# A change to a kernel

A Trainium2 kernel in raw Bass. Each change is traced through the code before it is run; then its result is given, and at the end why.

## The inputs

From the reference program:

~~~python
D_MODEL = 1024
BATCH = 1
SEQ = 512
DEPTH = 2
N_HEADS = 16
HEAD_DIM = 64
A_HEADS = 8
B_HEADS = 8
MOBA_BLOCK = 256
MOBA_TOPK = 3
MOBA_Q_CHUNK = 64
IDX_HEADS = 16
IDX_DIM = 64
DSA_TOPK_MAX = 256
DSA_Q_CHUNK = 128
DILATED_PATTERNS = ((128, 1), (512, 4), (2048, 16))
REL_BUCKETS = 32
REL_MAX_DIST = 128
D_FF = 2816
CONV_WIDTH = 3
RMS_EPS = 1e-6
DEPTH_2 = 1
CTX_LEN = 256
GRID_W = 64
BRANCH_WIDTH = 512
N_BRANCH = 3
A_KV_HEADS = 2
WINDOW = 128
B_KV_HEADS = 2
C_HEADS = 4
C_DK = 128
C_DV = 128
CHUNK = 64
BLOCK = 128
CONV_W = 3
ROPE_THETA = 10000.0
AXIS_ROPE_DIM = HEAD_DIM // 2
N_MOD = 6
EPS = 1e-6
NEG_BIG = -1e30
PROJ_SIZES = (A_HEADS * HEAD_DIM, A_KV_HEADS * HEAD_DIM, A_KV_HEADS * HEAD_DIM,
              B_HEADS * HEAD_DIM, B_KV_HEADS * HEAD_DIM, B_KV_HEADS * HEAD_DIM,
              C_HEADS * C_DK, C_HEADS * C_DK, C_HEADS * C_DK, C_HEADS * C_DV, C_HEADS * C_DV,
              N_BRANCH * D_MODEL)
PROJ_WIDTH = sum(PROJ_SIZES)
def setup_inputs(seed=0):
    out = dict(first_inputs(seed))
    for name, value in second_inputs(seed + 1).items():
        if name != "x":
            out[name + "_2"] = value
    return out
def setup_inputs(seed=0):
    import zlib
    import numpy as np
    out = dict(_drawn_inputs(seed))
    spreads = {}
    factors = {'idx_k_norm': 4.696,
     'attn_norm': 2.96,
     'final_norm': 2.809,
     'ctx_2': 4.4,
     'b_mod_2': 2.826,
     'norm_mix_2': 7.284,
     'norm_ffn_2': 9.971,
     'sink_a_2': 8.0,
     'qn_b_2': 8.0,
     'kn_b_2': 8.0,
     'gn_c_2': 8.0,
     'b_dw_2': 23.633}
    for name, (base, spread) in spreads.items():
        noise = np.random.default_rng([zlib.crc32(name.encode()), seed]).standard_normal(out[name].shape)
        drawn = base * np.exp(spread * noise) if base else spread * noise
        out[name] = jnp.asarray(drawn.astype(out[name].dtype))
    for name, factor in factors.items():
        out[name] = (out[name] * factor).astype(out[name].dtype)
    return out
~~~

## The kernel

This version passes the check below. Parts that the changes do not touch are left out, as marked.

~~~python
import math
from contextlib import ExitStack
import numpy as np
import concourse.bass as bass
from concourse import mybir
F = mybir.dt.float32
R = mybir.dt.float32r
U8 = mybir.dt.uint8
ALU = mybir.AluOpType
ACT = mybir.ActivationFunctionType
AX = mybir.AxisListType
S = 512
# ... lines 13 to 83 left out
    def up(self, step, by=1):
        self.n += by
        self.value[step] = self.n
        return self.sem, by
    def at(self, step):
        return self.sem, 0 if self.counting else self.value[step]
# ... lines 90 to 97 left out
        self.do, self.seen = do, {}
    def wait_ge(self, sem, value):
        if self.seen.get(id(sem), 0) < value:
            self.do.wait_ge(sem, value)
            self.seen[id(sem)] = value
# ... lines 103 to 106 left out
def build_in(nc, t, out, ctx):
    signals = []
    def signal(name):
        signals.append(Signal(ctx.enter_context(nc.semaphore(name))))
        return signals[-1]
# ... lines 112 to 115 left out
    def sb(name, shape, dt=F, at=None):
        n = int(np.prod(shape[1:])) * (1 if dt == U8 else 4)
        n = (n + 63) // 64 * 64
        if at is None:
            off = top[0]
            top[0] += n
        else:
            off = at
        assert off + n <= nc.sbuf_usable_end, (name, off + n)
        return nc.alloc_sbuf_tensor_at(name, list(shape), dt, offset=off)
    psum = ctx.enter_context(nc.psum_tensor("psum", [128, 4096], F))
    ps = [psum[:, i * 1024:i * 1024 + 1024] for i in range(4)]
    bank = [psum[:, i * 512:i * 512 + 512] for i in range(8)]
# ... lines 129 to 132 left out
    def in_blocks(x):
        return x.rearrange("p (i n) -> p i n", n=128)
    def turned(x):
        return x.rearrange("p (i n) -> p i n", n=128)[:, :, ::-1]
# ... lines 137 to 156 left out
    den = sb("den", [128, 16, 4])
# ... lines 158 to 165 left out
    Pr = sb("Pr", [128, 2, 2, S])
    PT = sb("PT", [128, 2, 4, S])
    mix_at = top[0]
    mixH = sb("mixH", [128, 8, S], R)
    mixL = sb("mixL", [128, 8, S], R)
# ... lines 171 to 173 left out
    kiT = Sp[:, 1, :]
    wiR = sb("wiR", [128, 4, 16])
# ... lines 176 to 182 stand in the diff
    gL = sb("gL", [128, HALF, S], R)
    cv = [sb(f"cv{i}", [128, S]) for i in range(2)]
# ... lines 185 to 195 left out
    wHx, wLx = [[sb(f"w{x}x{i}", [128, D], R, at=mark1 + (HALF * S * 4, 0)[i == 2] + 6144 + 4096 * (2 * (i % 2) + (x == "L")))
                 for i in range(3)] for x in "HL"]
# ... lines 198 to 213 left out
    nothing = sb("nothing", [128, 1])
    top[0] = hc_at + 16384
    SP = sb("SP", [128, 2, 2, 769])
# ... lines 217 to 242 left out
    kd = [sb("kd0", [128, 640]), kd1]
# ... lines 244 to 272 left out
        both = x[:, a:a + 2 * step].rearrange("p (u m) -> p u m", u=2)[:, :, 0:S]
# ... lines 274 to 280 left out
        both = PS[:, b_ - 1:b_ - 1 + 2 * 769].rearrange("p (u m) -> p u m", u=2)[:, :, 0:S:2 * b_]
# ... lines 282 to 302 left out
    d_ctx, d_band, d_lm, d_out = (signal(f"d_{x}") for x in ("ctx", "band", "lm", "out"))
    d_rope, d_park, d_back = several("d_rope", 2), signal("d_park"), several("d_back", 4)
    w_hi, w_lo, gemm = signal("w_hi"), signal("w_lo"), signal("gemm")
    ev_a, ev_v = signal("ev_a"), signal("ev_v")
    eps_s, x_s, sq_s, ss_v, ss_p, tot = (signal(x) for x in ("eps_s", "x_s", "sq_s", "ss_v", "ss_p", "tot"))
# ... lines 308 to 315 stand in the diff
    at_s, at_bz, at_i, at_m, at_x, at_r, at_p, at_t, at_c, at_pv, at_fh, at_low = (
        signal("at_" + x) for x in ("s", "bz", "i", "m", "x", "r", "p", "t", "c", "pv", "fh", "low"))
    ah_p = signal("ah_p")
    up_s, rt_mm, rt_c = signal("up_s"), signal("rt_mm"), signal("rt_c")
    cv_a, cv_v, sg_a, sg_p, gh_s, gl_s = (signal(x) for x in ("cv_a", "cv_v", "sg_a", "sg_p", "gh_s", "gl_s"))
    sg2, sgv = signal("sg2"), signal("sgv")
# ... lines 322 to 334 left out
        signal(x) for x in ("y_h", "y_lv", "y_lp", "m_g", "m_v", "m_p", "m_h", "m_l", "g_silu", "fin_s", "fin_g"))
    units = weight_units()
    at = {u: n for n, u in enumerate(units)}
# ... lines 338 to 361 left out
    def ac_high(ac, n):
        if n < len(units):
            ac.wait_ge(*d_raw[n % NR].at(n))
            if n in apart:
                ac.wait_ge(*gemm.at(at["wout", 0]))
            elif n >= NH:
                ac.wait_ge(*gemm.at(unit_before(n)))
            ac.do.activation(flat_of(wHb, n), flat_of(rawb, n), ACT.Copy).then_inc(*w_hi.up(n))
# ... lines 370 to 374 left out
    def pe_steps(pe, n, parts, group):
        H, L, kt = tiles_of(wHb, n), tiles_of(wLb, n), size(n)[0]
        if n:
            pe.wait_ge(*low_at(n))
        for k in range(kt):
            if n == 0 and k in (0, 4):
                pe.wait_ge(*(low_at(0) if k else half_lo.at(0)))
            for high, low, o, ready in parts:
                ready(k)
                pe.do.matmul(o, H[:, k, :], high(k), start=k == 0, stop=False)
                pe.do.matmul(o, H[:, k, :], low(k), start=False, stop=False)
                ins = pe.do.matmul(o, L[:, k, :], high(k), start=False, stop=k == kt - 1)
            if k == kt - 1:
                ins.then_inc(*gemm.up(n))
            if k % group == group - 1:
                yield
    def pe_unit(pe, n, *parts):
        for _ in pe_steps(pe, n, parts, size(n)[0]):
# ... lines 393 to 399 left out
    def h_part(pe, z, o):
        high, low, ready = norm_ready(pe, z, (hH, hL))
        return high, low, o, ready
    late = slice(128, S)
# ... lines 404 to 422 left out
    def ac_scale(ac, z, n, to=rs):
# ... lines 424 to 445 left out
        ins = pe.do.matmul(bank[7][:, tokens(t)], C("ones"), ssum[:, tokens(t)], start=True, stop=k == 7)
# ... lines 447 to 543 left out
    def ac_begin(ac):
        ac.wait_ge(*d_raw[0].at(0))
        ac.do.activation(flat_of(wHb, 0)[:, 0:512], flat_of(rawb, 0)[:, 0:512], ACT.Copy).then_inc(*half_hi.up(0))
        ac.do.activation(flat_of(wHb, 0)[:, 512:1024], flat_of(rawb, 0)[:, 512:1024], ACT.Copy).then_inc(*w_hi.up(0))
# ... lines 548 to 571 left out
    def ve_first_low(ve, high, low, a):
        ve.wait_ge(*high.at(0))
        ve.do.tensor_tensor(flat_of(wLb, 0)[:, a:a + 512], flat_of(rawb, 0)[:, a:a + 512],
                            flat_of(wHb, 0)[:, a:a + 512].bitcast(F), ALU.subtract).then_inc(*low.up(0))
# ... lines 576 to 582 left out
        def __init__(self, layer, u, name, index, kind, c, half=0):
# ... lines 584 to 587 left out
    def layer_units(layer):
        names = [("we", 0, "ki", 0)] + [("we", 1 + c, "qi", c) for c in range(8)] if layer == 0 else []
        for p in range(8):
            for i, kind in enumerate("qkv"):
                names.append(("we", 9 + (p // 4) * 12 + 4 * i + p % 4, kind, p) if layer == 0 else
                             ("wq1", 8 * i + p, kind, p))
        names += [(f"wo{layer}", 8 * half + m, "wo", m, half) for half in range(2) for m in range(8)]
        return [Unit(layer, u, *x) for u, x in enumerate(names)]
    fill = [layer_units(layer) for layer in range(2)]
    def qkv(layer, kind, p):
        return next(x for x in fill[layer] if x.kind == kind and x.c == p)
# ... lines 599 to 605 stand in the diff
        if x.kind == "wo":
            return x_s.at(((x.name, x.half), x.c))
        return ev_a.at(x.n)
    def layer_order(a):
        if a.layer == 1:
            out_ = [("ticks", 24)]
# ... lines 612 to 629 stand in the diff
                    next(ticks)
            elif what == "half":
# ... lines 632 to 640 stand in the diff
        for rest in (ticks, steps):
            for _ in rest:
                raise AssertionError("a layer's order is short")
    def pe_fill(pe, layer):
        def turn(x):
            pe.wait_ge(*ev_a.at(x.n))
            for i in range(4):
                ins = pe.do.transpose(x.bank[:, i * 128:i * 128 + 128], hf[x.c % 2][:, i * 128:i * 128 + 128], ident)
            ins.then_inc(*vt_mm.up((layer, x.c)))
        def mixed(half):
            def ready(k):
                pe.wait_ge(*at_low.at((attn[layer].key, 4 * half + k)))
            return lambda k: mixH[:, 4 * half + k, :], lambda k: mixL[:, 4 * half + k, :], ready
        for x in fill[layer]:
            if x.u >= (2 if layer else 4):
                pe.wait_ge(*evicted(fill[layer][x.u - 2]))
            elif layer == 1:
                pe.wait_ge(*up_s.at((0, 21, "g")))
            if x.kind == "wo":
                high, low, ready = mixed(x.half)
                part = (high, low, x.bank, ready)
            else:
                part = late_part(pe, x.bank) if x.kind == "qi" else h_part(pe, f"attn{layer}", x.bank)
            before_ = fill[layer][x.u - 1] if x.u else x
# ... lines 665 to 675 stand in the diff
                if i == 2 and layer and x.u == 2:
                    pe_factor(pe, 1)
                yield
    def ac_fill(ac, layer):
        def turn(x):
            ac.wait_ge(*vt_mm.at((layer, x.c)))
            if x.c >= 3:
                ac.wait_ge(*at_pv.at((attn[layer].key, x.c - 3)))
            ac.wait_ge(*rt_c.at(layer))
            for b in range(4):
                ins = ac.do.activation(vR[:, x.c % 3, b, :], x.bank[:, b * 128:b * 128 + 128], ACT.Identity,
                                       scale=rsT[:, b, 0:1])
            ins.then_inc(*vt_c.up((layer, x.c)))
        for x in fill[layer]:
            before_ = fill[layer][x.u - 1] if x.u else x
            for i in range(x.ticks):
                if i == (1 if x.kind == "wo" else 3) and before_.kind == "v":
                    turn(before_)
# ... lines 694 to 702 stand in the diff
                    ac_index_key(ac)
            elif x.kind == "v":
                ac.wait_ge(*gemm.at(x.n))
                if x.c >= 2:
                    ac.wait_ge(*vt_mm.at((layer, x.c - 2)))
                elif x.c == 0 and layer == 0:
                    ac.wait_ge(*ev_v.at((at["we", 0], "w")))
                ac.do.activation(hf[x.c % 2][:], x.bank, ACT.Copy).then_inc(*ev_a.up(x.n))
            ac_high(ac, x.n + 3)
            if x.kind == "wo" and x.half == 1:
                z = f"ffn{layer}"
                ac.wait_ge(*x_s.at(((x.name, 1), x.c)))
                if x.c == 0:
                    ac_last_total(ac, z)
                    ac.wait_ge(*gemm.at(qkv(layer, "v", 7).n))
# ... lines 718 to 720 left out
    def ve_fill(ve, layer):
        for x in fill[layer]:
            for i in range(x.ticks):
                if i == x.ticks // 2 and x.u:
                    ve_low(ve, fill[layer][x.u - 1].n + 3)
# ... lines 726 to 734 stand in the diff
                    ve_factor(ve, 0)
                elif x.c == 4:
                    ve_index_key(ve)
            elif x.kind in ("q", "k"):
                ve.wait_ge(*gemm.at(x.n))
                ve.wait_ge(*rs_s.at(f"attn{layer}"))
                if x.c >= 3:
                    ve.wait_ge(*at_s.at((attn[layer].key, 4 * (x.c - 3) + 2)))
                elif layer and x.u == 0:
                    ffn0_done(ve)
                if x.kind == "q":
                    ve.do.scalar_tensor_tensor(turned(qT[:, x.c % 3, :]), in_blocks(x.bank), -0.125, in_blocks(rs[:]),
                                               ALU.mult, ALU.mult).then_inc(*ev_v.up(x.n))
                else:
                    ve.do.tensor_tensor(kT[:, x.c % 3, :], x.bank, rs[:], ALU.mult).then_inc(*ev_v.up(x.n))
                if layer and x.kind == "k" and x.u == 1:
# ... lines 751 to 760 left out
    def sp_fill(sp, layer):
        for x in fill[layer]:
            for i in range(x.ticks):
                if i == x.ticks // 2 and x.u:
                    sp_raw(sp, fill[layer][x.u - 1].n + 6)
                if i < x.ticks - 1:
                    yield
            if x.u == len(fill[layer]) - 1:
                sp_raw(sp, x.n + 6)
# ... lines 770 to 777 stand in the diff
        pe.wait_ge(*ev_v.at((at["we", 0], "t")))
# ... lines 779 to 782 left out
        ins.then_inc(*ik_t.up(0))
    def ac_index_key(ac):
        ac.wait_ge(*ev_v.at((at["we", 0], "k2")))
        ac.wait_ge(*tot.at("attn0"))
        ac.do.activation(sq[0][:], kiT, ACT.Square).then_inc(*ik_sq.up(0))
        ac.wait_ge(*ik_mm.at(0))
# ... lines 789 to 794 stand in the diff
        ve.wait_ge(*rs_s.at("attn0"))
        ve.wait_ge(*gemm.at(k))
        ve.do.tensor_tensor(kiT[0:64, :], bank[0][0:64, :], rs[0:64, :], ALU.mult).then_inc(*ev_v.up((k, "k")))
        ve.do.tensor_tensor(kiT[64:128, :], bank[0][0:64, :], rs[0:64, :], ALU.mult).then_inc(*ev_v.up((k, "k2")))
        ve.do.scalar_tensor_tensor(hf[0][64:80, :], bank[0][64:80, :], 0.25, rs[64:80, :], ALU.mult,
                                   ALU.mult).then_inc(*ev_v.up((k, "w")))
        ve.wait_ge(*ev_v.at((k, "w")))
        ve.do.tensor_tensor(turned(wit[64:80, :]), in_blocks(hf[0][64:80, :]), in_blocks(rs[64:80, :]),
                            ALU.mult).then_inc(*ev_v.up((k, "t")))
    def ve_index_key(ve):
# ... lines 805 to 810 stand in the diff
    index_items += [(3, c) for c in range(8)]
# ... lines 812 to 817 left out
    def index_bank(n):
# ... lines 819 to 826 stand in the diff
            pe.wait_ge(*ik_w.at(0))
        elif n == 1:
            pe.wait_ge(*ik_ln.at(0))
            pe.wait_ge(*rt_c.at(0))
        else:
# ... lines 832 to 840 stand in the diff
        ac.wait_ge(*sc_mm.at(n))
        if n >= 2:
            ac.wait_ge(*sc_acc.at((n - 2, 1)))
        ac.do.activation(rl[:, n % 2, :, :W], ps[index_bank(n) // 2].rearrange("p (u n) -> p u n", u=2)[:, :, :W], ACT.Relu,
                         scale=0.125).then_inc(*sc_rl.up(n))
    def ve_index(ve, n):
        i, c, W = index_item(n)
        ve.wait_ge(*sc_rl.at(n))
        ve.wait_ge(*ik_w.at(0))
        for u in range(2):
            h = 2 * c + u
            w_ = wiR[:, i, h:h + 1]
            if h == 0:
                ve.do.tensor_scalar(sco[i][:], rl[:, n % 2, u, :W], w_, None, ALU.mult).then_inc(*sc_acc.up((n, u)))
# ... lines 855 to 863 left out
    def ve_keep(ve):
        for i in range(1, 4):
            ve.wait_ge(*tk_s.at((i, "c")))
            for r_ in range(KEEP // 8):
                if r_:
                    ve.wait_ge(*tk_s.at((i, r_ - 1, "r")))
                ve.do.max(m8[:], sco[i][:]).then_inc(*tk_s.up((i, r_, "m")))
                ve.wait_ge(*tk_s.at((i, r_, "m")))
                ve.do.match_replace(sco[i][:], m8[:], sco[i][:], LOW).then_inc(*tk_s.up((i, r_, "r")))
# ... lines 873 to 879 left out
    def wide_parts(s, u):
        g, _, i = wide_at(s)
# ... lines 882 to 901 left out
    def pe_wide_turn(pe, s, n):
# ... lines 903 to 905 left out
        else:
            pe.wait_ge(*ev_a.at(unit2("q", 0, 0)))
        pe.wait_ge(*at_p.at(("wide", s, 1)))
# ... lines 909 to 912 left out
    def pe_wide(pe):
        for s in range(wide_n + 2):
            if s < wide_n:
# ... lines 916 to 918 left out
                else:
                    pe.wait_ge(*ev_a.at(unit2("q", 0, 2)))
# ... lines 921 to 924 left out
                else:
                    pe.wait_ge(*ev_a.at((at["win", 4], "ctx")))
                for u, r in wide_issue(s):
                    blocks, at0, runs = wide_parts(s, u)
                    n_, r0 = sum(runs[:r]), 64 * u
# ... lines 930 to 936 left out
                ins.then_inc(*at_s.up(("wide", s)))
            if s >= 2:
                q = s - 2
                g, c, i = wide_at(q)
                if i == 0 and q:
# ... lines 942 to 948 stand in the diff
                for k in range(nb):
# ... lines 950 to 962 left out
    def ac_wide_turn(ac, s, n):
# ... lines 964 to 968 left out
        ac.do.activation(PU[:, 4 * n:4 * n + w_, :], bank[5 + k % 2][:, :128 * w_].rearrange("p (e n) -> p e n", n=128),
                         ACT.Copy).then_inc(*at_c.up(("wide", s, n)))
    def ac_wide(ac):
        for s in range(wide_n + 2):
            if s < wide_n:
                g, c, i = wide_at(s)
                lo, hi = g, 1 + wide_width(s)
                for u in range(2):
                    h = 8 * g + 2 * c + u
                    ac.wait_ge(*at_m.at(("wide", s, u)))
                    ac.do.activation(SP[:, s % 2, u, lo:hi], SP[:, s % 2, u, lo:hi], ACT.Exp, scale=-1.0,
                                     bias=mn[:, h:h + 1, i], accum_out=den[:, h:h + 1, i]).then_inc(*at_x.up(("wide", s, u)))
# ... lines 981 to 992 left out
            if s >= 2 and (s - 2) % 4 == 3:
                q = s - 2
                g, c, _ = wide_at(q)
# ... lines 996 to 999 left out
                ac.do.activation(mixed2[:, 4 * g + c, :], bank[7], ACT.Copy).then_inc(*at_fh.up(("wide", q // 4)))
            yield
    def ve_wide(ve):
        for s in range(wide_n + 2):
            if s < wide_n:
                g, c, i = wide_at(s)
                W = wide_width(s)
                ve.wait_ge(*at_s.at(("wide", s)))
# ... lines 1008 to 1022 left out
            if s < wide_n:
                g, c, i = wide_at(s)
                W = wide_width(s)
# ... lines 1026 to 1031 left out
                for u in range(2):
                    p_ = SP[:, s % 2, u, 1:1 + W]
                    ve.do.tensor_scalar(p_, p_, den[:, h + u:h + u + 1, i], None, ALU.mult).then_inc(*at_p.up(("wide", s, u)))
# ... lines 1035 to 1038 left out
    def beside(steps, more, late=0):
        for n, _ in enumerate(steps):
            for _ in range(3 if n < 2 else 1 if n < 32 or n < 63 and n % 2 == late else 2 if n >= 64 - late else 0):
                more()
    class Pairs:
        def __init__(self, key, layer):
            self.key, self.layer, self.n = key, layer, 32
        def block_of(self, s):
            return (3, 1, 2, 0)[s % 4]
        def score_at(self, s, u):
            i = self.block_of(s)
            if i == 1:
                return bank[(6, 5)[u]][:, :256]
            return bank[u][:, 384:512] if i == 0 else bank[u][:, :128 * (i + 1)]
        def turns_of(self, s):
            n = self.block_of(s) + 1
            return (bank[4][:, :256] if n == 1 else ps[2]).rearrange("p (u b n) -> p u b n", u=2, n=128)[:, :, 0:n, :]
        def end_of(self, s):
# ... lines 1057 to 1062 stand in the diff
                p = s // 4
                these = (s, s + 1) if s % 4 == 0 else (s + 1, s + 2)
# ... lines 1065 to 1070 left out
                pe.wait_ge(*ev_v.at(qkv(a.layer, "q", p).n))
                pe.wait_ge(*ev_v.at(qkv(a.layer, "k", p).n))
                for q in these:
                    i = a.block_of(q)
                    for u in range(2):
                        r0 = 64 * u
                        ins = pe.do.matmul(a.score_at(q, u), qT[r0:r0 + 64, p % 3, i * 128:i * 128 + 128],
                                           kT[r0:r0 + 64, p % 3, :128 * (i + 1)], start=True, stop=True)
                    if q == these[0]:
                        ins.then_inc(*at_s.up((a.key, q)))
                ins.then_inc(*at_s.up((a.key, these[1])))
            if (p := a.end_of(s - 2)) is not None:
                if p >= 1:
                    pe.wait_ge(*at_low.at((a.key, p - 1)))
# ... lines 1085 to 1090 left out
                                           PT[:, u, b, 128 * b:], start=b == 0, stop=b == 3)
                ins.then_inc(*at_pv.up((a.key, p)))
# ... lines 1093 to 1100 stand in the diff
                    pe.wait_ge(*at_m.at((a.key, q + 1, 1)))
                for u in range(2):
                    for b in range(a.block_of(q) + 1):
                        ins = pe.do.transpose(a.turns_of(q)[:, u, b, :], Pr[:, q % 2, u, b * 128:b * 128 + 128], ident)
                ins.then_inc(*at_t.up((a.key, q)))
            yield
    def ac_pairs(ac, a):
        for s in range(35):
            if s < 32:
                p, i = s // 4, a.block_of(s)
                W = 128 * (i + 1)
                if s >= 2:
                    ac.wait_ge(*at_t.at((a.key, s - 2)))
                for u in range(2):
                    h = 2 * p + u
                    ac.wait_ge(*at_m.at((a.key, s, u)))
                    ac.do.activation(Pr[:, s % 2, u, :W], Sp[:, u, :W], ACT.Exp, scale=-1.0, bias=mn[:, h:h + 1, i],
                                     accum_out=den[:, h:h + 1, i]).then_inc(*at_x.up((a.key, s, u)))
            yield
            if (p := a.end_of(s - 2)) is not None:
                ac.wait_ge(*at_pv.at((a.key, p)))
                ac.do.activation(in_blocks(mixH[:, p, :]), turned(bank[7]), ACT.Copy).then_inc(*at_fh.up((a.key, p)))
            if 1 <= s <= 32:
# ... lines 1124 to 1127 left out
                    ac.wait_ge(*at_pv.at((a.key, q // 4 - 1)))
                ac.do.activation(PT[:, :, 0:i + 1, i * 128:i * 128 + 128],
# ... lines 1130 to 1139 stand in the diff
            if (p := a.end_of(s - 3)) is not None:
                ve.wait_ge(*at_fh.at((a.key, p)))
                ve.do.tensor_tensor(in_blocks(mixL[:, p, :]), turned(bank[7]), in_blocks(mixH[:, p, :]).bitcast(F),
                                    ALU.subtract).then_inc(*at_low.up((a.key, p)))
            if s < 32:
                p, i = s // 4, a.block_of(s)
                W = 128 * (i + 1)
                ve.wait_ge(*at_s.at((a.key, s)))
                for u in range(2):
                    h = 2 * p + u
                    if s:
                        ve.wait_ge(*at_x.at((a.key, s - 1, u)))
                    ve.do.tensor_tensor_reduce(Sp[:, u, :W], a.score_at(s, u), bias(h, i, s, u), 1.0, BIG, ALU.add,
                                               ALU.min, mn[:, h:h + 1, i]).then_inc(*at_m.up((a.key, s, u)))
            yield
            if s < 32:
                p, i = s // 4, a.block_of(s)
                dcol = den[:, 2 * p:2 * p + 2, i]
                ve.wait_ge(*at_x.at((a.key, s, 0)))
# ... lines 1159 to 1165 stand in the diff
            yield
    def rows_of(a):
        return 16 if a.key == "C1" else 0
    def is_masked(a, s):
        return a.key == "E0" and s >= 16 and a.block_of(s) > 0
    def sp_toeplitz(sp, a, p):
        for h in (2 * p, 2 * p + 1):
            if p >= 2:
                s = 4 * (p - 2) + 3
                sp.wait_ge(*at_m.at((a.key, s, h % 2)))
                if is_masked(a, s):
                    sp.wait_ge(*at_bz.at((a.key, s, h % 2)))
            elif a.key == "E0":
                sp.wait_ge(*d_toep.at(0))
            else:
                ffn0_done(sp)
            src = bass.AP(t["toep"].tensor, (rows_of(a) + h) * TOEP, [[1, 128], [1, 512]])
            sp.do.dma_start(tm[h % 4][:], src).then_inc(*d_tm[h % 4].up((a.key, h), 16))
    def sp_tiles(sp, a):
        for s in range(35):
            if s == 0:
                sp_toeplitz(sp, a, 0)
                sp_toeplitz(sp, a, 1)
            elif s % 4 == 1 and 5 <= s < 28:
                sp_toeplitz(sp, a, s // 4 + 1)
            yield
# ... lines 1192 to 1200 left out
    def po_masked(po, a):
        steps = [s for s in range(32) if is_masked(a, s)]
        for k, s in enumerate(steps):
            i = a.block_of(s)
            W = 128 * (i + 1)
            for u in range(2):
# ... lines 1207 to 1209 left out
                if k:
                    po.wait_ge(*at_m.at((a.key, steps[k - 1], u)))
                else:
                    po.wait_ge(*(ik_mm.at(0), tot.at("attn0"))[u])
                po.do.tensor_tensor(sq[u][:, :W], tm[h % 4][:, 384 - 128 * i:512], sco[i][:],
                                    ALU.add).then_inc(*at_bz.up((a.key, s, u)))
    def ac_last_total(ac, z):
        ac.wait_ge(*tot.at({"ffn0": "attn0", "attn1": "ffn0", "ffn1": "attn1", "ctx": "ffn1", "end1": "ctx",
                            "final": ("ffn2", 1)}[z]))
        if z == "ffn0":
            ac.wait_ge(*at_m.at(("E0", 31, 1)))
            ac.wait_ge(*ik_k.at(0))
# ... lines 1222 to 1230 left out
    def ve_add(ve, key, m, b, n):
        ve.wait_ge(*gemm.at(n))
# ... lines 1233 to 1293 left out
    def pe_ffn(pe, layer):
        up, down, z = f"up{layer}", f"dn{layer}", normed[layer]
# ... lines 1296 to 1299 left out
        for half in range(2):
# ... lines 1301 to 1321 left out
            for m in range(8):
# ... lines 1323 to 1330 left out
                steps = pe_steps(pe, at[down, half * 8 + m], [(tiles(gH), tiles(gL), bank[4 + m % 3], ready)], 1)
# ... lines 1332 to 1371 left out
        for n, _ in ns:
# ... lines 1373 to 1384 left out
        up, down, z = f"up{layer}", f"dn{layer}", normed[layer]
# ... lines 1386 to 1477 left out
    def ve_ffn(ve, layer, scale=None):
        up, down, z = f"up{layer}", f"dn{layer}", normed[layer]
# ... lines 1480 to 1564 left out
            ve.do.scalar_tensor_tensor(gc, modT[:, 8:16, 1], 1.0, M("mix2"), ALU.add, ALU.mult).then_inc(*bl.up("gc"))
# ... lines 1566 to 1598 left out
        up, down = f"up{layer}", f"dn{layer}"
# ... lines 1600 to 1641 left out
    def unit2(kind, g, c):
        return at["win", {"q": (0, 6)[g] + c, "k": (4, 10)[g], "v": (5, 11)[g]}[kind]]
# ... lines 1644 to 1688 left out
    def ac_head_square(ac, key):
        src, _, _, squares, _, _ = head_rows(key)
        ac.do.activation(squares, src, ACT.Square).then_inc(*hn_s.up(key))
    def pe_head_sum(pe, key):
        _, _, _, squares, _, b = head_rows(key)
        pe.wait_ge(*hn_s.at(key))
        pe.do.matmul(b, C("blk"), squares, start=True, stop=True).then_inc(*hn_mm.up(key))
    def ac_head_log(ac, key):
        _, _, _, _, factor, b = head_rows(key)
        ac.wait_ge(*hn_mm.at(key))
        ac.do.activation(factor, b, ACT.Ln, scale=1.0 / 64, bias=eps_t[:, 0:1]).then_inc(*hn_ln.up(key))
# ... lines 1700 to 1702 left out
        ac.do.activation(factor, factor, ACT.Exp, scale=-0.5).then_inc(*hn_rs.up(key))
    def ve_head(ve, key):
        src, _, gain, _, factor, _ = head_rows(key)
# ... lines 1706 to 1708 left out
    def pe_tile(pe, n, part, k, last=False, tell=None):
        high, low, o, ready = part
        H, L, kt = tiles_of(wHb, n), tiles_of(wLb, n), size(n)[0]
# ... lines 1712 to 1714 left out
        ins = pe.do.matmul(o, L[:, k, :], high(k), start=False, stop=k == kt - 1)
# ... lines 1716 to 1742 left out
                    pe_tile(pe, n, h_part(pe, "mix2", bank[2 * i]), k, k == KD - 1)
        pe.wait_ge(*ev_a.at((ns[0], "ctx")))
        for k, _ in enumerate(pe_steps(pe, unit2("v", 1, 0), [h_part(pe, "mix2", bank[0]), c_part(pe, bank[1][:, :CTX])], 1)):
# ... lines 1746 to 1753 left out
        for k, _ in enumerate(pe_steps(pe, unit2("q", 0, 0), [h_part(pe, "mix2", bank[6])], 1)):
# ... lines 1755 to 1758 left out
        for k, _ in enumerate(pe_steps(pe, unit2("q", 0, 1), [h_part(pe, "mix2", bank[0])], 1)):
# ... lines 1760 to 1762 left out
        for k, _ in enumerate(pe_steps(pe, unit2("q", 0, 2), [h_part(pe, "mix2", bank[2])], 1)):
            if k == 3:
                pe.wait_ge(*t6_c.at((1, 1)))
        for _ in pe_steps(pe, unit2("q", 0, 3), [h_part(pe, "mix2", bank[1])], 1):
# ... lines 1767 to 1777 left out
    def ac_query(ac, g, c, b):
        n = unit2("q", g, c)
        ac.wait_ge(*gemm.at(n))
        if g:
            rotated(ac, ("q", 0, c))
            ac.wait_ge(*rp_c.at(("q", 0, c)))
        ac.do.activation(qtmp[c], bank[b], ACT.Copy, scale=(-0.125, 1.0)[g]).then_inc(*ev_a.up(n))
# ... lines 1785 to 1814 left out
    def ve_block2(ve):
        ve.wait_ge(*mod_last(47))
        ve.do.scalar_tensor_tensor(gm, modT[:, 8:16, 0], 1.0, M("mix2"), ALU.add, ALU.mult).then_inc(*bl.up("gm"))
# ... lines 1818 to 1830 left out
        for k in range(KD):
            ve.wait_ge(*x_s.at((("dn1", 1), k)))
            if k >= 2:
                ve.wait_ge(*hl_v.at(("mix2", k - 2)))
            ve.do.scalar_tensor_tensor(hf[k % 2][:], xt(k), sc1[:, 48 + k:49 + k], rr[:], ALU.mult,
                                       ALU.mult).then_inc(*hf_s.up(("mix2", k)))
# ... lines 1837 to 1857 left out
    def ve_stream(ve, a, b):
        ve.wait_ge(*rs_s.at("end1"))
# ... lines 1860 to 1864 left out
        for key in ropes2:
            po_rope(po, key)
    def sp_block2(sp):
# ... lines 1868 to 1883 left out
        for c in range(4):
            sp_raw(sp, unit2("q", 1, c) + 6)
            if c < 3:
                sp_rope(sp, ("q", 1, c))
        sp.wait_ge(*x_s.at(("fin1", 7)))
# ... lines 1889 to 1899 stand in the diff
    def pe_query_tick(pe, c, i):
        if i == 1:
            pe.wait_ge(*(hn_ln.at(("q", 1, c - 1)) if c else ev_a.at(unit2("q", 0, 3))))
            pe_head_sum(pe, ("q", 1, c))
    def ac_queries(ac):
# ... lines 1905 to 1911 stand in the diff
                    ac_head_square(ac, ("q", 1, c))
# ... lines 1913 to 1937 left out
    def g_begin(lane):
        lane.wait_ge(*at_pv.at(("wide", wide_n - 1)))
        lane.wait_ge(*at_fh.at(("wide", wide_n // 4 - 1)))
        lane.wait_ge(*at_p.at(("wide", wide_n - 1, 1)))
    def g_order():
        out_ = [("ticks", 0, 2), ("sc", 0, 0), ("fa", 0, 1), ("fb", 0, 0), ("ticks", 0, 2), ("fv", 0, 1), ("sc", 0, 1),
                ("silu", 0), ("ke", 0, 0), ("kd", 0, 0), ("fb", 0, 1), ("ke", 0, 1), ("kd", 0, 1), ("ticks", 0, 4), ("v6", 0),
                ("ticks", 0, 99)]
        for h in range(4):
            def ticks_(n, last):
                return ("ticks", h + 1, n if h < 3 else last)
            def split(*cs):
                return [(x, c) for c in cs for x in ("yh", "yl")] if h == 3 else []
            def opens(*xs):
                return [(x, h + 1, d) for x, d in xs] if h < 3 else []
            out_ += [("rest", h), ("d", h, 0), ("x", h, 0), ("kt", h, 0), ("kt", h, 1), ("d", h, 2), ticks_(3, 3)]
            out_ += [("w", h, 0), ("x", h, 2), ticks_(5, 5), ("kv", h, 0), ("kv", h, 1), ("w", h, 1), ("state", h, 0)]
            out_ += [("tail", h - 1), ("yc", h - 1)] if h else []
            out_ += [ticks_(2, 1)]
            out_ += [("use", h, 0), ("d", h, 3), ("w", h, 2), ticks_(2, 3), ("x", h, 3)]
            out_ += [("use", h, 1), ("cp", h, 0), ("d", h, 4), ("w", h, 3), ("state", h, 1), *split(0), ticks_(4, 4), ("x", h, 4)]
# ... lines 1959 to 1967 stand in the diff
            out_ += [("ticks", h + 1, 99)]
        return out_
# ... lines 1970 to 1978 left out
        return bank[1] if gate_of[n] in (0, 2) else bank[0]
# ... lines 1980 to 1988 left out
        return ev_a.at(n if what in "qsg" else (n, "ctx"))
    def pe_heads(pe, h):
        if h == 0:
            yield from pe_queries(pe)
            pe.wait_ge(*ev_a.at(unit2("q", 1, 3)))
        for n, what in fill_units(h):
# ... lines 1995 to 2004 left out
                for i, _ in enumerate(pe_steps(pe, n, [h_part(pe, "mix2", bank[0])], 2)):
# ... lines 2006 to 2009 left out
                yield from pe_steps(pe, n, [h_part(pe, "mix2", gate_bank(n))], 1)
            else:
                yield from pe_steps(pe, n, [h_part(pe, "mix2", bank[0]), c_part(pe, bank[1][:, :CTX])], 1)
    def ac_heads(ac, h):
        if h == 0:
            yield from ac_queries(ac)
        for n, what in fill_units(h):
# ... lines 2017 to 2022 left out
            ac.wait_ge(*gemm.at(n))
# ... lines 2024 to 2052 left out
        for n, what in fill_units(h):
# ... lines 2054 to 2061 left out
    def ticks(gens, make, lane, h, n):
        if h not in gens:
            gens[h] = make(lane, h)
        for _ in range(n):
# ... lines 2066 to 2383 left out
        for n, _ in fill_units(0)[-3:]:
# ... lines 2385 to 2388 left out
    def pe_merge(pe):
# ... lines 2390 to 2404 left out
        steps = [pe_steps(pe, at["wout", m], [(tiles(mH), lambda k: mLs[k][:], bank[4 + m], lambda k: pe.wait_ge(*m_l.at(k)))], 1)
# ... lines 2406 to 2456 left out
    def ve_merge(ve):
# ... lines 2458 to 2480 left out
        for m in range(6):
            n = at["wout", m]
            ve.wait_ge(*gemm.at(n))
# ... lines 2484 to 2495 left out
    def po_merge(po):
        for n, (m, br) in enumerate(MERGE):
# ... lines 2498 to 2502 left out
            if br == 2:
# ... lines 2504 to 2507 left out
                po.do.tensor_tensor(mLs[m][:], accs[m], mH[:, m, :].bitcast(F), ALU.subtract).then_inc(*m_l.up(m))
# ... lines 2509 to 2529 left out
    def tensor_program(pe):
        pe.wait_ge(*warm_s.at(0))
# ... lines 2532 to 2538 stand in the diff
        pe_block2(pe)
        gens = {}
        beside(pe_wide(pe), lambda: ticks(gens, pe_heads, pe, 0, 1))
# ... lines 2542 to 2544 left out
    def scalar_program(ac):
# ... lines 2546 to 2559 left out
        for m in (6, 7):
            ac.wait_ge(*x_s.at((("dn2", 1), m)))
            ac_half_square(ac, "final", m, 1)
            for k in range(7) if m == 6 else (7,):
                ac.wait_ge(*sq_s.at(("final", k, 1) if k >= 6 else ("final", k)))
                x_ = xt(k)[:, tokens(1)]
                ac.do.activation(x_, x_, ACT.Copy, scale=M("final2", k, k + 1)).then_inc(*fin_g.up(k))
# ... lines 2567 to 2617 left out
        for n, _ in fill_units(0)[:-3]:
# ... lines 2619 to 2636 left out
    def _(e):
        sync_program(Lane(e))
    @blk.tensor
    def _(e):
        tensor_program(Lane(e))
    @blk.vector
    def _(e):
        vector_program(Lane(e))
    @blk.scalar
    def _(e):
        scalar_program(Lane(e))
    @blk.gpsimd
    def _(e):
# ... lines 2650 to 2700 left out
def lay(i):
# ... lines 2702 to 2727 left out
    we = g["w_in_even"][0]
# ... lines 2729 to 2761 left out
~~~

## The check

Each version is built for the chip and then run in the instruction-level simulator with its race detector on. The run must end, and the outputs must be finite and agree with the reference within bounds. A version can fail by a data race, a semaphore race, a deadlock, NaN or inf, wrong values, a read of memory that it has not written, or a refusal by the build. The simulator fills memory that was never written with NaN and refuses most reads of bytes that still belong to an earlier tile.

## Change 1, to the kernel above

~~~diff
--- before.py
+++ after.py
@@ -176,7 +176,8 @@
     rsT = sb("rsT", [128, 4, 16])
     sco = [None] + [sb(f"sco{i}", [128, 128 * (i + 1)]) for i in range(1, 4)]
     m8 = sb("m8", [128, 8])
-    qiA, qiB = [sb(f"qi{i}", [128, 4, S], at=mix_at + 16384 * i + 8192) for i in range(2)]
+    qiS = [sb(f"qi{c}", [128, 2, 384], R, at=mix_at + 3072 * c) for c in range(8)]
+    kiH, kiL = [sb(f"ki{x}", [128, S], R, at=mix_at + 24576 + 2048 * (x == "L")) for x in "HL"]
     rl, wit = Pr, Sp[:, 0, :]
     top[0] = mark1
     gH = sb("gH", [128, HALF, S], R)
@@ -308,8 +309,8 @@
     rs_ln, rs_s, hf_s, hh_s, hs_s, hl_v, hl_p = (
         signal(x) for x in ("rs_ln", "rs_s", "hf_s", "hh_s", "hs_s", "hl_v", "hl_p"))
     tab, tab_v = signal("tab"), signal("tab_v")
-    ik_sq, ik_mm, ik_ln, ik_rs, ik_k, ik_t, ik_w = (
-        signal(x) for x in ("ik_sq", "ik_mm", "ik_ln", "ik_rs", "ik_k", "ik_t", "ik_w"))
+    ik_sq, ik_mm, ik_ln, ik_rs, ik_k, ik_h, ik_l, ik_t, ik_w = (
+        signal(x) for x in ("ik_sq", "ik_mm", "ik_ln", "ik_rs", "ik_k", "ik_h", "ik_l", "ik_t", "ik_w"))
     sc_mm, sc_rl, sc_acc, tk_s = signal("sc_mm"), signal("sc_rl"), signal("sc_acc"), signal("tk_s")
     vt_mm, vt_c = signal("vt_mm"), signal("vt_c")
     at_b = signal("at_b")
@@ -599,7 +600,7 @@
     def evicted(x):
         if x.kind == "ki":
             return ev_v.at((x.n, "w"))
-        if x.kind in ("q", "k") or x.kind == "qi" and x.c % 2 == 0:
+        if x.kind in ("q", "k", "qi"):
             return ev_v.at(x.n)
         if x.kind == "v":
             return vt_c.at((x.layer, x.c))
@@ -612,18 +613,17 @@
             per = [(3, 3)] * 28 + [(2, 2)] * 6 + [(0, 0)]
             last = 8 + 32
         else:
-            out_ = [("ticks", 54)]
+            out_ = [("ticks", 58)]
             for n in range(24):
-                out_ += [("ticks", 1)] + ([("scores", n)] if n % 2 == 0 else [])
-                out_ += [("index", n), ("ticks", 1)] + ([("keep", 1)] if n >= 11 else [])
+                out_ += [("ticks", 1), ("index", n), ("ticks", 1)] + ([("keep", 1)] if 11 <= n < 16 else [])
             out_.append(("ticks", 2))
-            per = [(4, 3)] * 10 + [(3, 3)] * 14 + [(2, 2)] * 6 + [(2, 1)] * 4 + [(0, 0)]
+            per = [(4, 3)] * 6 + [(3, 3)] * 18 + [(2, 2)] * 6 + [(2, 1)] * 4 + [(0, 0)]
             last = 2 + 32
         for s, (n, m) in enumerate(per):
-            keep = [("keep", 2 + s % 2)] if a.layer == 0 and s < 16 else []
+            keep = [("keep", ((3, 3, 3, 3, 3, 3, 3, 3, 3, 3, 3, 3, 3, 3, 3, 2))[s])] if a.layer == 0 and s < 16 else []
             out_ += [("half", s), ("ticks", n), ("half", s)] + keep + [("ticks", m)]
         return out_ + [("ticks", last)]
-    def follow(a, ticks, steps, index=None, keep=None, scores=None):
+    def follow(a, ticks, steps, index=None, keep=None):
         for what, n in layer_order(a):
             if what == "ticks":
                 for _ in range(n):
@@ -632,9 +632,6 @@
                 next(steps)
             elif what == "index" and index is not None:
                 index(n)
-            elif what == "scores" and scores is not None:
-                for i in range(n, n + 2):
-                    scores(i)
             elif what == "keep" and keep is not None:
                 for _ in range(n):
                     next(keep, None)
@@ -665,11 +662,11 @@
             for i, _ in enumerate(pe_steps(pe, x.n, [part], 1)):
                 if i == (1 if x.kind == "wo" else 3) and before_.kind == "v":
                     turn(before_)
-                if i == 1 and x.kind == "qi" and x.c == 1:
+                if i == 5 and x.kind == "qi" and x.c == 1:
                     pe_first_norm(pe)
-                if i == 3 and x.kind == "qi" and x.c == 2:
+                if i == 5 and x.kind == "qi" and x.c == 2:
                     pe_factor(pe, 0)
-                if i == 7 and x.kind == "qi" and x.c == 4:
+                if i == 3 and x.kind == "qi" and x.c == 5:
                     pe_index_key(pe)
                 if i == 1 and layer and x.u == 1:
                     pe_total(pe, "attn1", S)
@@ -694,9 +691,10 @@
                 if i < x.ticks - 1:
                     yield
             if x.kind == "qi":
-                if x.c % 2:
-                    ac.wait_ge(*gemm.at(x.n))
-                    ac.do.activation(turned(qi(x.c)[:, late]), in_blocks(x.bank[:, late]), ACT.Copy).then_inc(*ev_a.up(x.n))
+                ac.wait_ge(*gemm.at(x.n))
+                for u in range(2):
+                    r_ = slice(64 * u, 64 * u + 64)
+                    ac.do.activation(turned(qiS[x.c][r_, u, :]), in_blocks(x.bank[r_, late]), ACT.Copy).then_inc(*ev_a.up((x.n, u)))
                 if x.c == 1:
                     ac_scale(ac, "attn0", S)
                 elif x.c == 4:
@@ -726,9 +724,11 @@
                 if i < x.ticks - 1:
                     yield
             if x.kind == "qi":
-                if x.c % 2 == 0:
-                    ve.wait_ge(*gemm.at(x.n))
-                    ve.do.tensor_copy(turned(qi(x.c)[:, late]), in_blocks(x.bank[:, late])).then_inc(*ev_v.up(x.n))
+                for u in range(2):
+                    r_, other = slice(64 * u, 64 * u + 64), slice(64 - 64 * u, 128 - 64 * u)
+                    ve.wait_ge(*ev_a.at((x.n, u)))
+                    ve.do.tensor_tensor(turned(qiS[x.c][other, u, :]), in_blocks(x.bank[r_, late]),
+                                        turned(qiS[x.c][r_, u, :].bitcast(F)), ALU.subtract).then_inc(*ev_v.up((x.n, u) if u == 0 else x.n))
                 if x.c == 1:
                     ve_index_factors(ve)
                 elif x.c == 2:
@@ -770,8 +770,6 @@
             if x.kind == "qi" and x.c == 2:
                 sp_table(sp)
             yield
-    def qi(c):
-        return (qiA, qiB)[c // 4][:, c % 4, :]
     def pe_index_key(pe):
         pe.wait_ge(*ik_sq.at(0))
         pe.do.matmul(bank[6], C("blk"), sq[0][:], start=True, stop=True).then_inc(*ik_mm.up(0))
@@ -789,6 +787,8 @@
         ac.do.activation(ssum[:], bank[6], ACT.Ln, scale=1.0 / 64, bias=eps_t[:, 0:1]).then_inc(*ik_ln.up(0))
         ac.wait_ge(*ik_ln.at(0))
         ac.do.activation(ssum[:], ssum[:], ACT.Exp, scale=-0.5).then_inc(*ik_rs.up(0))
+        ac.wait_ge(*ik_k.at(0))
+        ac.do.activation(kiH[:], kiT, ACT.Copy).then_inc(*ik_h.up(0))
     def ve_index_factors(ve):
         ve_table(ve)
         k = at["we", 0]
@@ -805,6 +805,9 @@
         ve.wait_ge(*ik_rs.at(0))
         ve.wait_ge(*ev_v.at((at["we", 0], "k2")))
         ve.do.scalar_tensor_tensor(kiT, kiT, M("idxk"), ssum[:], ALU.mult, ALU.mult).then_inc(*ik_k.up(0))
+        ve.wait_ge(*ik_h.at(0))
+        ve.wait_ge(*ik_k.at(0))
+        ve.do.tensor_tensor(kiL[:], kiT, kiH[:].bitcast(F), ALU.subtract).then_inc(*ik_l.up(0))
         ve.wait_ge(*ik_t.at(0))
         ve.do.tensor_copy(wiR[:].rearrange("p a b -> p (a b)"), bank[5][:, 0:64]).then_inc(*ik_w.up(0))
     index_items = [(1, c) for c in range(7)] + [(2, 0), (2, 1), (2, 2), (1, 7)] + [(2, c) for c in range(3, 8)]
@@ -819,8 +822,8 @@
         return (4, 6, 0)[n % 3]
     def pe_index(pe, n):
         i, c, W = index_item(n)
-        pe.wait_ge(*ik_k.at(0))
-        pe.wait_ge(*(ev_v, ev_a)[c % 2].at(at["we", 1 + c]))
+        pe.wait_ge(*ik_l.at(0))
+        pe.wait_ge(*ev_v.at(at["we", 1 + c]))
         if n >= 3:
             pe.wait_ge(*sc_rl.at(n - 3))
         elif n == 0:
@@ -832,9 +835,9 @@
             pe.wait_ge(*ev_v.at((at["we", 0], "t")))
             pe.wait_ge(*ev_v.at(at["we", 1]))
         for u in range(2):
-            r0 = 64 * u
-            ins = pe.do.matmul(bank[index_bank(n) + u][:, :W], qi(c)[r0:r0 + 64, i * 128:i * 128 + 128],
-                               kiT[r0:r0 + 64, :W], start=True, stop=True)
+            o, q_ = bank[index_bank(n) + u][:, :W], qiS[c][:, u, i * 128 - 128:i * 128]
+            pe.do.matmul(o, q_, kiH[:, :W], start=True, stop=False)
+            ins = pe.do.matmul(o, q_, kiL[:, :W], start=False, stop=True)
         ins.then_inc(*sc_mm.up(n))
     def ac_index(ac, n):
         W = index_item(n)[2]
@@ -942,7 +945,7 @@
                     pe.wait_ge(*at_fh.at(("wide", q // 4 - 1)))
                 pe.wait_ge(*t6_c.at((g, 0)))
                 pe.wait_ge(*t6_c.at((g, 1)))
-                pe.wait_ge(*rs_ln.at("end1"))
+                pe.wait_ge(*ev_a.at(unit2("q", 1, 0)))
                 pe.wait_ge(*at_c.at(("wide", q, len(wide_groups(q)) - 1)))
                 parts = [wide_parts(q, u)[0] for u in range(2)]
                 nb = len(parts[0])
@@ -1057,6 +1060,8 @@
             return s // 4 if 0 <= s < 32 and s % 4 == 3 else None
     E0, C1 = Pairs("E0", 0), Pairs("C1", 1)
     attn = (E0, C1)
+    def shared(a, s):
+        return () if a.layer else (0, 1) if s < 16 else (1,)
     def pe_pairs(pe, a):
         for s in range(35):
             if s < 32 and s % 4 < 2:
@@ -1093,8 +1098,8 @@
             yield
             if 1 <= s <= 32:
                 q = s - 1
-                pe.wait_ge(*at_p.at((a.key, q, 0)))
-                pe.wait_ge(*(ah_p if a.layer == 0 else at_p).at((a.key, q, 1)))
+                for u in range(2):
+                    pe.wait_ge(*(ah_p if u in shared(a, q) else at_p).at((a.key, q, u)))
                 if q:
                     pe.wait_ge(*at_c.at((a.key, q - 1)))
                 if q % 4 == 0:
@@ -1130,10 +1135,11 @@
                                  a.turns_of(q), ACT.Copy).then_inc(*at_c.up((a.key, q)))
             if s < 32 and a.layer == 0:
                 i = a.block_of(s)
-                p_ = Pr[:, s % 2, 1, :128 * (i + 1)]
-                h = 2 * (s // 4) + 1
                 ac.wait_ge(*at_r.at((a.key, s)))
-                ac.do.activation(p_, p_, ACT.Identity, scale=den[:, h:h + 1, i]).then_inc(*ah_p.up((a.key, s, 1)))
+                for u in shared(a, s):
+                    h = 2 * (s // 4) + u
+                    p_ = Pr[:, s % 2, u, :128 * (i + 1)]
+                    ac.do.activation(p_, p_, ACT.Identity, scale=den[:, h:h + 1, i]).then_inc(*ah_p.up((a.key, s, u)))
             yield
     def ve_pairs(ve, a, bias):
         for s in range(35):
@@ -1159,7 +1165,9 @@
                 ve.wait_ge(*at_x.at((a.key, s, 1)))
                 ve.do.reciprocal(dcol, dcol).then_inc(*at_r.up((a.key, s)))
                 ve.wait_ge(*at_r.at((a.key, s)))
-                for u in range(1 if a.layer == 0 else 2):
+                for u in range(2):
+                    if u in shared(a, s):
+                        continue
                     h = 2 * p + u
                     p_ = Pr[:, s % 2, u, :128 * (i + 1)]
                     ve.do.tensor_scalar(p_, p_, den[:, h:h + 1, i], None, ALU.mult).then_inc(*at_p.up((a.key, s, u)))
@@ -1889,11 +1897,12 @@
         sp.do.dma_start(t["park"], XT[:]).then_inc(*d_park.up(0, 16))
         sp_rope(sp, ("q", 1, 3))
     def pe_queries(pe):
-        pe.wait_ge(*ev_a.at(unit2("q", 0, 1)))
         for c in range(4):
-            if c:
-                pe.wait_ge(*ev_a.at(unit2("q", 1, c - 1)))
-            for i, _ in enumerate(pe_steps(pe, unit2("q", 1, c), [h_part(pe, "mix2", bank[0])], 2)):
+            if c == 0:
+                pe.wait_ge(*rs_ln.at("end1"))
+            else:
+                pe.wait_ge(*ev_a.at(unit2("q", 1, c - 1) if c > 1 else unit2("q", 0, 1)))
+            for i, _ in enumerate(pe_steps(pe, unit2("q", 1, c), [h_part(pe, "mix2", bank[0 if c else 7])], 2)):
                 if c:
                     pe_query_tick(pe, c - 1, i)
                 yield
@@ -1905,7 +1914,7 @@
         for c in range(4):
             for i in range(4):
                 if i == 3:
-                    ac_query(ac, 1, c, 0)
+                    ac_query(ac, 1, c, 0 if c else 7)
                     ac_high(ac, unit2("q", 1, c) + 3)
                     ac.wait_ge(*ev_a.at(unit2("q", 1, c)))
                     ac.wait_ge(*hn_mm.at(query_before(("q", 1, c))))
@@ -1959,9 +1968,9 @@
             out_ += [("use", h, 2), ("cp", h, 1), ("w", h, 4), ("d", h, 5), ("qe", h), *split(1), ticks_(2, 4), ("x", h, 5)]
             out_ += [("use", h, 3), ("cp", h, 2), ("w", h, 5), ("d", h, 6), *split(2), ticks_(3, 4), ("x", h, 6)]
             out_ += [("use", h, 4), ("cp", h, 3), ("w", h, 6), ("d", h, 7), ("qa", h), *split(3), ticks_(3, 4), ("x", h, 7)]
-            out_ += [("use", h, 5), ("cp", h, 4), ("w", h, 7), *opens(("fa", 0)), *split(4), ticks_(2, 4)]
+            out_ += [("use", h, 5), ("cp", h, 4), ("w", h, 7), *opens(("fa", 0)), ticks_(2, 4)]
             out_ += [("use", h, 6), ("cp", h, 5), *opens(("fv", 0), ("fa", 1), ("sc", 0)), ticks_(3, 3)]
-            out_ += [("use", h, 7), ("cp", h, 6), *opens(("fb", 0), ("ke", 0), ("kd", 0)), *split(5), ticks_(2, 2), ("cp", h, 7), ticks_(1, 1)]
+            out_ += [("use", h, 7), ("cp", h, 6), *opens(("fb", 0), ("ke", 0), ("kd", 0)), ticks_(2, 2), ("cp", h, 7), *split(4, 5), ticks_(1, 1)]
             out_ += [*opens(("fv", 1)), ("out", h), ("o", h), *opens(("sc", 1)), *split(6, 7), ticks_(3, 2)]
             out_ += [*opens(("fb", 1), ("ke", 1), ("kd", 1)), ticks_(1, 0)]
             out_ += [("v6", h + 1), ("tsum", h)] if h < 3 else [("tsum", h), ("tail", h), ("yc", h)]
@@ -2532,7 +2541,7 @@
         for i in range(3):
             ins = pe.do.matmul(bank[7], ssum[:, 0:128], ssum[:], start=True, stop=True)
         ins.then_inc(*warm_p.up(0))
-        follow(E0, pe_fill(pe, 0), pe_pairs(pe, E0), scores=lambda n: pe_index(pe, n))
+        follow(E0, pe_fill(pe, 0), pe_pairs(pe, E0), lambda n: pe_index(pe, n))
         pe_ffn(pe, 0)
         follow(C1, pe_fill(pe, 1), pe_pairs(pe, C1))
         pe_ffn(pe, 1)
~~~

### Trace

1. Hunks, in order.
- SBUF: qiA and qiB go; eight `qiS` [128,2,384] R tiles and `kiH`, `kiL` come, all over mixH/mixL.
- Signals: `ik_h`, `ik_l` added.
- `evicted`: every qi uses `ev_v.at(x.n)`.
- `layer_order`: tick counts, keep counts, and one `index` per n; `scores` is gone from it and from `follow`.
- `pe_fill`: first_norm and factor move to later k, index_key to a later unit.
- `ac_fill`/`ve_fill`: each qi is split into high and low halves.
- `qi()` removed; kiH on ACT, kiL on VE.
- `pe_index`: waits and matmuls change.
- `pe_wide`: waits `ev_a` of q(1,0) instead of `rs_ln` "end1".
- `shared`: at_p/ah_p division between VE and ACT.
- `pe_queries`/`ac_queries`: c=0 goes to bank 7.
- `g_order`: split(4) and split(5) move later.
- `tensor_program`: `index` callback.

2. Bytes. One qiS is 2*384*4 = 3072; eight end at mix_at+24576. kiH takes 24576 to 26623, kiL 26624 to 28671. mixH and mixL cover 32768, so nothing spills and the tiles are disjoint. Whether something in left-out lines also aliases mix_at in layer 0 cannot be seen.

3. Does attention overwrite qiS while it is read? mixH[:,0,:] now overlaps qiS[0]. ACT writes it after `at_pv` (E0,0), which PE raises in its "half" steps. All 24 `index` entries precede the first "half", and matmuls complete in program order. mixL is written after `at_fh`. The reuse is ordered.

4. Algebra of the split. u=0: r_ = 0:64, other = 64:128. ACT writes high into rows 0:64 of column block 0; VE writes bank minus high into rows 64:128 of the same block. u=1: r_ = 64:128, other = slice(0,64); mirrored. kiT holds the same 64 rows twice (`kiT[0:64]`, `kiT[64:128]`). With K=128, q_·kiH gives qh·kh + ql·kh, and q_·kiL adds qh·kl + ql·kl. That is the full product. Column `i*128-128:i*128` for i=1..3 gives 0..383, matching `late` = 128:512, each block reversed as before. start True then False, stop on the second: one group per bank. The sum is right.

5. Operands. The VE subtract has one PSUM and one SBUF input, so neither the two-PSUM rule nor the differing-SBUF-quadrant hang applies. For u=0 the output starts at 64 while inputs start at 0, the same shift as the passing `kiT[64:128, :]` from `bank[0][0:64, :]`. R outputs with a bitcast(F) read occur in the mixL line too. 384 splits into 3 blocks of 128 in both views.

6. Sync of the qi eviction. ACT waits gemm, then raises (x.n,0), (x.n,1). VE waits each before its subtract, so gemm is ordered through ACT. While VE reads bank rows 0:64 for u=0, ACT may still read rows 64:128 for u=1. Is that a PSUM collision? The Trainium skill's PSUM page puts collisions per bank and 32-partition quadrant, different quadrants of one bank being clean. ACT uses quadrants 2 and 3, VE 0 and 1. Next, VE u=1 waits ACT u=1, so those do not overlap either. In SBUF, ACT u=1 writes block 1 rows 64:128 and VE u=0 writes block 0 rows 64:128: distinct bytes. PE reuses the bank after `ev_v.at(x.n)`, raised last. That closes.

7. Key chain. ACT at c=4: square, ik_sq, waits ik_mm, Ln, Exp, ik_rs, waits ik_k, Copy, ik_h. VE at c=4: its eviction needs ACT's c=4 copies, which come first; then ik_rs, ik_k, wait ik_h, kiL, ik_l, then ik_t. PE gives ik_mm at c=5, i=3. Can PE get there? Unit c=5 has u=6 and waits `evicted` of u=4, which is c=3, done by VE earlier. Its weights' low half, n=6, is made in VE's unit u=4. No edge goes back to VE after c=4. PE then waits ev_v "t", from VE's c=1. No cycle.

8. first_norm at c=1,i=5: ACT's `ac_scale` and VE's `rs_s` wait follow unit c=1. PE's next eviction wait is unit c=3 (u=4), on qi c=1, and VE evicts that before calling `ve_index_factors`. pe_factor at c=2,i=5 feeds rt_c; its own waits are left out, but the producer of rs follows gemm of c=1, already issued. No cycle appears.

9. Tick totals. Old: 54+48+2, per 70+84+24+12 = 190, last 34: 328. New: 58+48+2, per 42+108+24+12 = 186, 34: 328. per has 6+18+6+4+1 = 35 entries, for 35 steps of s. The "order is short" assertion stays silent.

10. Index order. If a unit has 8 ticks, index(0) comes after tick 59, past the c=5 key at about tick 52. n=6 (c=6) is at tick 71, after unit c=6 ends at 64; n=10 (c=7) at tick 79, after 72. `sc_rl.at(n-3)` looks to earlier ACT items. Bank reuse at n=2 waits `ev_v.at(we 1)`, now raised after both halves, and (we 0,"t"). `ik_l` follows `ik_h`, so both key tiles are ready. Each qiS byte is written before `ev_v.at(at["we", 1+c])`.

11. Keeps. Before: 13+8*5 = 53. After: n=11..15 gives 5, then 15*3+2 = 47, total 52. KEEP and the yields are left out. Is 52 enough? Three blocks of 16 rounds would need 48 and a few closing steps; this cannot be settled, and `next(keep, None)` tolerates surplus. Block 1 scores end at n=10, so keeping from 11 is sound. Masked steps begin at s=16, after the last keep.

12. shared. For E0, s<16: ACT scales u=0 and 1, raising ah_p for both; VE skips both. s=16..31: ACT u=1, VE u=0. C1: VE both, ACT none. PE picks ah_p or at_p by the same function. ACT waits at_r, hence the reciprocal of both columns. Pr reuse waits at_t. Printed waits on `at_p` for E0 are only PE's.

13. Bank 7 for q(1,0). PE waits `rs_ln` "end1" before writing, the wait that formerly guarded PV. PV for q=0 at s=2 now waits `ev_a` of q(1,0). `beside` gives 3 ticks after each of the two yields of s=0; c=0 takes 4, so PE issues its gemm before s=1, and ACT's i=3 is also its fourth tick, before ACT's s=2. No deadlock. c=1 waits q(0,1) for bank 0; c=2 waits q(1,1); c=3 waits q(1,2). c=1 need not wait q(1,0), which sits in another bank.

14. g_order. For h=3 the splits are 0,1,2,3,(4,5),(6,7), each once; all lanes take one order, and later issue only delays yh/yl. Their consumers' hidden waits stay keyed.

15. Weighing: no printed line gives a fault. The riskiest access is the concurrent half-bank reading by ACT and VE, closed by the quadrant separation of r_ and by `ve.wait_ge(*ev_a.at((x.n, u)))`. Residual risks are unseen aliases of mix_at and the keep count. The forecast is a pass.

Verdict before the run: it passes the check (chance of passing: 73 in 100).

### Result

The version failed with a data race.

~~~text
PsumBankConflict: PSUM bank conflict (core 0): DVE READ(psum) and the earlier PE WRITE(psum) both use PSUM bank 0, partitions 0-31, and nothing orders them: the earlier instruction is PE instruction #467 and engine DVE is only synchronized with PE instructions through #466.
Prior Instruction I-1699 :  PE Matmult out=[dt.float32@psum_set+384:[[4096, 128], [1, 128]]] in=[dt.float32@kT_87_set:[[1536, 64], [1, 128]], dt.float32@qT_86_set:[[1536, 64], [1, 128]]] start_tensor_calc=True stop_tensor_calc=True tile_size=(64, 128) tile_position=(0, 0) 
Current Instruction I-13798 : DVE TENSOR_TENSOR_REDUCE_ADD_MIN wait:S[at_s]>=3 out=[dt.float32@Sp_81_set:[[1024, 128], [1, 384]], dt.float32@mn_71_set+2:[[64, 128], [4, 1]]] in=[dt.float32@psum_set:[[4096, 128], [1, 384]], dt.float32@tm0_77_set+128:[[512, 128], [1, 384]], 1000000000000000000000000000000, 1] isa_opcode=174 verify=True op_name=TENSOR_TENSOR_REDUCE_ADD_MIN rd1_en=True subdim=0 shape=CustomDveShape.TTSS imm2=0.0 row=1 perf_max=0 stateful=False 
~~~

## Trying a fix

The reader is `ve_pairs` at s=2 (`at_s` >= 3, 384 columns of bank 0). The writer is PE #467, step 3's u=0 score at psum+384: `score_at` puts blocks 2 and 0 in one bank. `pe_pairs` at s=1 raises `at_s` for 2 before issuing 3's matmuls. Assuming eight ticks per projection unit, the old 54+48+2 put halves 1 and 2 at ticks 111 and 118; VE's `gemm` wait for k at 112 covered the gap. The new 58 moves them to 115 and 122, where tick 120 ends a v unit, evicted by ACT alone. So `("ticks", 58)` likely exposed it. VE must wait for both scores; an explicit wait beats restoring tick luck. The qT/kT reuse wait also names +2 although 3 reads those tiles, so it becomes +3.

~~~diff
--- before.py
+++ after.py
@@ -740,5 +740,5 @@
                 ve.wait_ge(*rs_s.at(f"attn{layer}"))
                 if x.c >= 3:
-                    ve.wait_ge(*at_s.at((attn[layer].key, 4 * (x.c - 3) + 2)))
+                    ve.wait_ge(*at_s.at((attn[layer].key, 4 * (x.c - 3) + 3)))
                 elif layer and x.u == 0:
                     ffn0_done(ve)
@@ -1151,5 +1151,5 @@
                 p, i = s // 4, a.block_of(s)
                 W = 128 * (i + 1)
-                ve.wait_ge(*at_s.at((a.key, s)))
+                ve.wait_ge(*at_s.at((a.key, s + (s % 4 == 2))))
                 for u in range(2):
                     h = 2 * p + u
~~~

PE issues both scores of a pair back to back with no wait between, so waiting for the second count orders VE after every write to banks 0 and 1 and cannot create a cycle. Both layers use the line. No semaphore, byte or tick count changes. The risk is another ordering that rested on the old tick phase, in left-out waits, or a later fault in the keeps, bank 7 or the moved splits, none of which this run reached. Chance of passing: 72 in 100.

The patched version passed the check.

The pass confirms that waiting for both scores removes the reported conflict; the patched version was not run on a chip. This cures the fault and gives up only the overlap of step 2's reduction with step 3's score matmuls. The `+ 3` hunk was not tested alone, and no message shows a fault there: at eight ticks per unit, the `ve.wait_ge(*gemm.at(x.n))` before it already comes after step 3's score matmuls of pair `x.c - 3`. "every write to banks 0 and 1" holds only for that pair's writes and earlier ones. "none of which this run reached" is false of the keeps: those at `11 <= n < 16` precede step 2. The try's eight ticks per unit, and its claim that a v unit is "evicted by ACT alone", rest in part on left-out lines, and the old count of 54 was not tried with the rest of the change.

## Why change 1 failed

The Trainium skill's PSUM page sets the rule by bank and quadrant, so VE's read and PE's write conflict even on disjoint columns of `bank[u]`. The early `at_s` also stands in the passing kernel, where VE's `gemm.at(x.n)` wait for k of pair 1 likely gave the order. On a chip the page gives `PSUM_COLLISION` and wrong reads if the two overlap, and nothing in the failing version prevents that; overlap there is not run.

The trace in hindsight. Step 9 is true but stopped short: it added the ticks to 328 and closed with "The "order is short" assertion stays silent". A total says nothing about which unit's wait falls between two attention steps. The shift from 54 to 58 was likely the change that mattered.

Step 12 looked at the pairs only for the scaling and reuse of `Pr`. No step visited `score_at`, or compared `ve.wait_ge(*at_s.at((a.key, s)))` with the early increment at `these[0]`. Both together would have shown an unordered PE write. Finding the old cover then needed the printed q/k branch with its `gemm` wait and the absence of a v case on VE. Lines 751 to 760 of `ve_fill` are left out, so that absence is not fully printed; the message shows only that no wait of VE covered PE #467.

Step 15's "no printed line gives a fault" is therefore false, and its riskiest access was the wrong one. The quadrant argument of step 6 and the sums of steps 2 and 9 hold. The patched version's pass showed no second fault.

To carry over. When a change shifts interleaving counts, recheck each PSUM bank that takes a further PE write after the semaphore its reader waits on, and find which wait between them covers that write; the eviction of a v unit here gives VE none.
